# A change to a kernel

A Trainium2 kernel in raw Bass. Each change is traced through the code before it is run; then its result is given, and at the end why.

## The inputs

From the reference program:

~~~python
D_MODEL = 1024
BATCH = 1
SEQ = 256
DEPTH = 2
CTX_LEN = 256
GRID_W = 64
N_HEADS = 16
HEAD_DIM = D_MODEL // N_HEADS
D_FF = 2816
N_MIXERS = 2
NA_KH_MAX = 8
NA_KW = 16
NA_QC = 16
NA_KBW = 2 * NA_KW
CONV_W = 3
ROPE_BASE = 10000.0
N_MOD = 9
N_NA_LAYERS = (DEPTH + N_MIXERS - 1) // N_MIXERS
N_CONV_LAYERS = DEPTH // N_MIXERS
DN_ALPHA = (2.0 * DEPTH) ** 0.25
DN_BETA = (8.0 * DEPTH) ** -0.25
LN_EPS = 1e-6
N_META = 16
CHUNK = 128
PAD = CHUNK
ROPE_THETA = 10000.0
EPS = 1e-6
LB_FLOOR = 1e-30
RET_HEADS = 4
RET_DK = 128
RET_DV = 256
HG_HEADS = 8
HG_DK = 128
HG_DV = 128
DA_HEADS = 8
DA_DH = 64
DA_DV = 2 * DA_DH
N_BRANCH = 3
BRANCH_WIDTH = 1024
Q_BLOCK = 128
MASK_VALUE = -1e30
RET_QK_W = RET_HEADS * RET_DK
RET_V_W = RET_HEADS * RET_DV
HG_K_W = HG_HEADS * HG_DK
HG_V_W = HG_HEADS * HG_DV
DA_QK_W = DA_HEADS * 2 * DA_DH
DA_V_W = DA_HEADS * DA_DV
IN_WIDTH = sum(IN_SPLITS)
F32 = jnp.float32
_drawn_inputs = setup_inputs
def setup_inputs(seed=0):
    out = dict(first_inputs(seed))
    for name, value in second_inputs(seed + 1).items():
        if name != "x":
            out[name + "_2"] = value
    return out
def setup_inputs(seed=0):
    import zlib
    import numpy as np
    out = dict(_drawn_inputs(seed))
    spreads = {}
    factors = {'na_rpb': 26.951,
     'hg_lb_2': 13.119,
     'da_subln_g_2': 4.827,
     'norm_ffn_g_2': 2.842,
     'ffn_conv_b_2': 5.51,
     'norm_final_g_2': 8.114}
    for name, (base, spread) in spreads.items():
        noise = np.random.default_rng([zlib.crc32(name.encode()), seed]).standard_normal(out[name].shape)
        drawn = base * np.exp(spread * noise) if base else spread * noise
        out[name] = jnp.asarray(drawn.astype(out[name].dtype))
    for name, factor in factors.items():
        out[name] = (out[name] * factor).astype(out[name].dtype)
    return out
~~~

## The kernel

This version passes the check below. Parts that the changes do not touch are left out, as marked.

~~~python
from contextlib import ExitStack
import math
import numpy as np
import concourse.bass as bass
from concourse import mybir
F32 = mybir.dt.float32
F32R = mybir.dt.float32r
I32 = mybir.dt.int32
ALU = mybir.AluOpType
ACT = mybir.ActivationFunctionType
AX = mybir.AxisListType
P = 128
D = 1024
KT = D // P
F = 2816
FT = F // P
SEQ = 256
CTX = 256
N_META = 16
T1 = SEQ + CTX
T2 = N_META + SEQ
DEPTH = 2
PW = 512
UW = 256
NSLOT = 4
SHALLOW = ((0, 4), (4, 4))
DEEP = ((0, 4), (4, 4), (8, 4), (12, 4), (16, 3), (19, 3))
ADA = DEPTH * 9 * D // PW
# ... lines 29 to 35 stand in the diff
HH = 8
DH = 8
ALPHA = (2.0 * DEPTH) ** 0.25
EPS = 1e-6
IN_W = 13312
TURN = 4
# ... lines 42 to 44 left out
COLS = {}
_at = 0
for _name, _n in (("c", 2 * KT), ("ada_b", DEPTH * 9 * KT), ("ln_g", DEPTH * 3 * KT), ("ln_b", DEPTH * 3 * KT),
                  ("mix_g", DEPTH * KT), ("ffn_g", DEPTH * KT), ("final_g", KT), ("sc_w", 3 * KT),
                  ("conv_w", DEPTH * 3 * 2 * FT), ("conv_b", DEPTH * 2 * FT), ("hg_lb", DEPTH * KT),
                  ("subln", DEPTH), ("lam", DEPTH * 4)):
    COLS[_name] = _at
    _at += _n
NCOL = _at
# ... lines 54 to 116 left out
def gemm_steps(w):
    steps = []
    def add(name, units, src, layer=0, t0=0, T=SEQ, kch=SHALLOW, unroll=False):
        steps.append(dict(name=name, units=units, src=src, layer=layer, t0=t0, T=T, kch=kch, unroll=unroll))
    def plain(ap, col0=0):
        v = ap.rearrange("(k p) n -> p k n", p=P)
        def src(u, k0, nk):
# ... lines 124 to 127 left out
    def paired(ap, first, second):
        v = ap.rearrange("(k p) n -> p k n", p=P)
        def src(u, k0, nk):
# ... lines 131 to 155 left out
    for layer in range(DEPTH):
        w_in = w["w_in_2"][layer]
        for n, kinds in enumerate(((("store", 4, 0, 0), ("store", 4, 1024, 8), ("gate", 4, 2048, 16)),
# ... lines 159 to 161 left out
            for kind, units, at, tile in kinds:
# ... lines 163 to 168 left out
                steps[-1]["rope"] = {0: {1: (0, 1), 2: (2, 3), 3: (4, 5)}, 1024: {0: (6, 7)},
                                     7168: {u: (2 * u - 2, 2 * u - 1) for u in range(1, 8)}}.get(at, {})
                steps[-1]["values"] = {2048: 0, 6144: 1, 7168: 2}.get(at)
# ... lines 172 to 179 left out
        add("conv", FT, paired(w["w_ffn_in_2"][layer], 0, F), layer, t0=needed(layer), T=T2)
# ... lines 181 to 183 left out
    U, S = 0, 0
    for s in steps:
        s["U0"], s["S0"] = U, S
        U += s["units"]
        S += s["units"] * len(s["kch"])
    return steps, S
def part_hosts():
    return [S0 + x * n // parts for S0, n, parts in ADA_HOSTS for x in range(parts)]
HOST = part_hosts()
# ... lines 193 to 199 stand in the diff
    ctx = ExitStack()
    with ctx:
        def sem(name):
            return ctx.enter_context(nc.semaphore(name))
        base = 16512
        arena = nc.sbuf_usable_end - 64
        class Region:
            def __init__(self, at):
                self.at = at
            def take(self, name, shape, dt=F32):
                off = (self.at + 31) // 32 * 32
                size = 4 * int(np.prod(shape[1:]))
                self.at = off + size
                assert self.at <= arena, (name, self.at, arena)
                return nc.alloc_sbuf_tensor_at(name, shape, dt, offset=off)
        R = Region(base)
        raw = R.take("raw", [P, NSLOT, 4, UW])
        high = R.take("high", [P, NSLOT, 4, UW], F32R)
        low = R.take("low", [P, NSLOT, 4, UW], F32R)
        x_at = R.at
        X = R.take("X", [P, KT, T1])
        cols = R.take("cols", [P, NCOL])
# ... lines 222 to 226 left out
        rs_at = (R.at + 31) // 32 * 32
        RS = R.take("RS", [P, 2, T1])
        epsc = R.take("epsc", [P, 2])
        dst = R.take("dst", [P, 4, 4])
        common_end = R.at
        A = Region(common_end)
        XX = A.take("XX", [P, 2, KT, T1], F32R)
        XH, XL = XX[:, 0, :, :], XX[:, 1, :, :]
        xl_at = A.at - 4 * KT * T1
        ACC = Region(xl_at).take("ACC", [P, T1])
        inner = A.at
        GG = A.take("GG", [P, 2, FT, T1], F32R)
        GH, GL = GG[:, 0, :, :], GG[:, 1, :, :]
        GU = Region(inner).take("GU", [P, 4, T1])
        A2 = Region(inner)
        TC = A2.take("TC", [P, KT, T1])
        TQ = A2.take("TQ", [P, KT, T1])
        E1 = Region(A.at)
# ... lines 245 to 263 stand in the diff
        NV = A4.take("NV", [P, 4, D])
        NVT = A4.take("NVT", [P, KT, T1])
        TBZ = A4.take("TBZ", [P, NH * 6 * GRID_W + CTX])
        TB = TBZ[:, 0:NH * 6 * GRID_W].rearrange("p (h j c) -> p h j c", j=6, c=GRID_W)
        NT = Region(A4.at - 4 * (NH * 6 * GRID_W + CTX) - 4 * KT * T1)
        SB = NT.take("SB", [P, 4, T1])
        PT = NT.take("PT", [P, 4, T1])
        SB2 = Region(e1_at).take("SB2", [P, 2, T1])
        nst = A4.take("nst", [P, 6, 4])
        A5 = Region(inner + 2 * 4 * FT * T1 // 2)
        UP = A5.take("UP", [P, KT, SEQ + 2])
        CV = A5.take("CV", [P, KT, SEQ])
        A5.at = max(A5.at, e1_end)
        con2 = Region(arena // 32 * 32 - 4 * NC2 - 32).take("con2", [P, NC2])
        B = Region(common_end)
# ... lines 279 to 282 left out
        SQ = Region(nhl_at).take("SQ", [P, KT, T2])
# ... lines 284 to 291 left out
        MI = B.take("MI", [P, 24, T2])
        MJ = B.take("MJ", [P, 8, T2])
        MG = B.take("MG", [P, 8, T2])
        assert B.at <= arena - 4 * NC2 - 96
        QB = Region(oh_at).take("QB", [P, KT, T2])
        QB1 = Region(x_at).take("QB1", [P, KT, T2])
        DEC = Region(x_at).take("DEC", [P, 3 * RH, T2])
        GR1 = Region(x_at + 4 * KT * T2).take("GR1", [P, 6, T2])
        GR2 = Region(con1_at + 4 * P).take("GR2", [P, 2, T2])
        GR = Region(x_at).take("GR", [P, KT, T2])
        AM = Region(ol_at).take("AM", [P, KT, T2])
        B2 = Region(b_inner)
        G2H = B2.take("G2H", [P, FT, T2], F32R)
        G2L = B2.take("G2L", [P, FT, T2], F32R)
# ... lines 306 to 308 left out
        TN = Region(b_inner).take("TN", [P, KT, T2])
        PS = ctx.enter_context(nc.psum_tensor("PS", [P, 8, PW], F32))
# ... lines 311 to 313 left out
        s_bias = sem("bias_loaded")
        s_ones = sem("ones_set")
        s_raw = [sem(f"raw_slot{q}_loaded") for q in range(NSLOT)]
        s_part = [sem(f"ada_slot{q}_loaded") for q in range(len(parts_at))]
        s_raw0 = [sem(f"raw_first_panel{n}_loaded") for n in range(ADA_FIRST)]
# ... lines 319 to 325 stand in the diff
        s_added = sem("high_products_added")
        s_gb = sem("conv_hidden_ready")
        s_hh = sem("hidden_high")
        s_hl = sem("hidden_low")
        s_adarow = sem("ada_row_ready")
# ... lines 331 to 349 left out
        s_std = sem("standardised_halves")
        s_res = sem("residual_ready")
# ... lines 352 to 372 left out
        def ahead(s, i, p):
            nch = len(s["kch"])
            for c in range(nch):
                S = s["S0"] + 2 * nch * i + nch * p + c + NSLOT
                nk = s["kch"][c + NSLOT][1] if c + NSLOT < nch else 4
                yield S, slot_of(s, p, c), nk, not isinstance(S, int) or S < n_chunks
        def behind(eng, s, split, epilogue, second=None, between=None, after=None, ahead_of=None):
            def two(i, first=False):
                for p in range(2):
                    u = 2 * i + p
                    *early, (S_last, slot_last, nk_last, more) = ahead(s, i, p)
                    for S, slot, nk, wanted in early:
                        if wanted:
                            split(S, slot, nk)
                    if first and not p and between:
# ... lines 388 to 397 left out
            if not s.get("begun"):
# ... lines 399 to 405 left out
        def unit_of(S):
            s = next(s for s in reversed(steps) if s["S0"] <= S)
            return s["U0"] + (S - s["S0"]) // len(s["kch"])
        def previous(A):
            return next((B for B in range(A - 1, -1, -1) if part_slot[B] == part_slot[A]), None)
# ... lines 411 to 421 stand in the diff
        def flat(ap):
            return ap.rearrange("p a t -> p (a t)")
        def bc(ap, n):
            return bass.AP(ap.tensor, ap.offset, [ap.ap[0], [0, n], *ap.ap[1:]])
        def sm(name, c=0):
# ... lines 427 to 435 left out
        SUM_BANK, VAR_BANK, COL_BANK, ROW_BANK = 4, 5, 5, 6
        def bank(p, j, n=1):
            return PS[:, 2 * p + j:2 * p + j + n, :]
        def ones_pair(b, src, T, v):
            for k in (2 * v, 2 * v + 1):
                last = nc.tensor.matmul(PS[:, b, 0:T], ones[:], src[:, k, 0:T], start=(k == 0), stop=(k == KT - 1))
# ... lines 442 to 446 left out
        def row_acc(T):
            return ACC[:, T1 - T:T1]
        def ones_sum(dst, src, n):
            for k in range(n):
                last = nc.tensor.matmul(dst, ones[:], src[:, k, :], start=(k == 0), stop=(k == n - 1))
# ... lines 452 to 466 left out
        s_nrot = sem("na_rotated")
        s_nrc = sem("na_rope_cosine_parts")
        s_nr1 = sem("na_sin_part")
# ... lines 470 to 563 left out
        def tail_logs(act, layer, n, half):
# ... lines 565 to 572 left out
            src = PS[:, 2 + 2 * half:4 + 2 * half, :].rearrange("p b (h t) -> p (b h) t", h=2)
# ... lines 574 to 598 left out
        def values_pe(pe, s, n):
            t0, wd = CHUNKS[n]
            src = (MI[:, 8:16, :], MJ, MI[:, 16:24, :])[s["values"]]
# ... lines 602 to 615 left out
        def rope_pe(pe, s, tiles, freed):
            first = rope_first(s)
            rot = cc("rot_d" if s["at"] == 7168 else "rot_r", P)
            pe.wait_ge(s_free, freed)
            for u in tiles:
                if first + u >= 2:
                    pe.wait_ge(s_rope1, first + u - 1)
                nc.tensor.matmul(PS[:, 6 + u % 2, 0:T2], rot, MI[:, u, :], start=True, stop=True).then_inc(s_rot, 1)
        def rope_dve(dve, s, tiles):
            first = rope_first(s)
            sin = cc("sin_d" if s["at"] == 7168 else "sin_r")
            for u in tiles:
                dve.wait_ge(s_rot, first + u + 1)
                if u >= 2:
                    dve.wait_ge(s_rope2, first + u - 1)
                nc.vector.tensor_tensor(EX[:, u % 2, :], PS[:, 6 + u % 2, 0:T2], sin,
                                        ALU.mult).then_inc(s_rope1, 1)
            for u in tiles:
                dve.wait_ge(s_rope1, first + u + 1)
                dve.wait_ge(s_ropec, first + u + 1)
                nc.vector.tensor_tensor(MI[:, u, :], MI[:, u, :], EX[:, u % 2, :], ALU.add).then_inc(s_rope2, 1)
        def rope_pool(pool, s, n):
            first = rope_first(s)
            cos = cc("cos_d" if s["at"] == 7168 else "cos_r")
            for u in range(n):
                pool.wait_ge(s_rot, first + u + 1)
# ... lines 642 to 836 left out
        def da_act(act, layer, early_split, early_gate):
# ... lines 838 to 846 left out
            for t in range(DU + 7):
# ... lines 848 to 876 left out
                if t in DA_FILLS:
                    x = DA_FILLS.index(t)
                    if x % 2:
                        act.wait_ge(s_chunk, merge_step(layer, 2)["S0"] + x + 5)
# ... lines 881 to 1194 left out
        def hg_dve(dve, link, layer, early_split, early_gate):
# ... lines 1196 to 1210 left out
            def pick_level(n, c):
# ... lines 1212 to 1218 left out
                for t0, wd, src in parts:
                    src = src.rearrange("p a (h t) -> p (a h) t", t=wd)
# ... lines 1221 to 1297 left out
        def na_values_act(act, h):
            n, a = divmod(h, 2)
            act.wait_ge(s_nvt, h + 1)
            nc.scalar.copy(NV[:, n, a * PW:(a + 1) * PW], PS[:, SUM_BANK, :]).then_inc(s_nvc, 1)
# ... lines 1302 to 1319 left out
        def na_pe(pe, U_end):
# ... lines 1321 to 1325 left out
            for j in range(NU // 2 + 3):
                if j == 1:
                    pe.wait_ge(s_nvc, KT)
                    pe.wait_ge(s_mod, ADA // TURN)
# ... lines 1330 to 1459 left out
        def rms_act(act, m):
# ... lines 1461 to 1464 left out
            nc.scalar.activation(RS[:, 1, 0:T2], RS[:, 0, 0:T2], ACT.Exp, scale=-0.5).then_inc(s_rrd, 1)
# ... lines 1466 to 1469 left out
        def rms_dve(dve, m, name, layer):
# ... lines 1471 to 1476 left out
            for k in range(KT):
                out = s_rmod if m < 4 else s_modd_final
                nc.vector.scalar_tensor_tensor(TN[:, k, :], H[:, k, :], col(name, layer * KT + k),
                                               RS[:, 1, 0:T2], ALU.mult, ALU.mult).then_inc(out, 1)
# ... lines 1481 to 1486 left out
        def _(sp):
            def ada_src(n, c):
                layer, i = divmod(n, ADA // DEPTH)
                v = w["ada_w"][layer].rearrange("(k p) n -> p k n", p=P)
                return [v[:, 2 * c + x, PW * i:PW * i + PW] for x in range(2)]
            def load(dst, loaded, parts):
                for src, ks, ns in parts:
                    sp.dma_start(dst[:, ks, ns], src).then_inc(loaded, 16)
            def load_ada(dst, loaded, n, c):
                for x, src in enumerate(ada_src(n, c)):
                    d = dst[:, 2 * x:2 * x + 2, :].rearrange("p a n -> p (a n)")
                    sp.dma_start(d, src).then_inc(loaded, 16)
# ... lines 1499 to 1510 stand in the diff
                for c, (k0, nk) in enumerate(s["kch"]):
                    S, slot = S0 + c, slot_of(s, p, c)
                    if not isinstance(S, int) or S >= NSLOT:
                        sp.wait_ge(s_low, S + 1)
                    if not isinstance(S, int) or S:
                        load(raw[:, slot], s_raw[slot], s["src"](u, k0, nk))
                    for A in issued_after(S):
                        load_part(A)
            for n in (0, 2, 1, 3):
                if n == 1:
                    load(raw[:, 0], s_raw[0], steps[0]["src"](0, *SHALLOW[0]))
                for c in range(4):
                    load_ada(raw0[:, 4 * FIRST_PLACE[n] + c], s_raw0[n], n, c)
            for s in steps:
                nch = len(s["kch"])
                if rolled(s):
                    with sp.Fori(0, s["units"] // 2) as i:
                        for p in range(2):
                            load_unit(s, 2 * i + p, p, s["S0"] + nch * (2 * i + p))
                else:
                    for u in range(s["units"]):
                        load_unit(s, u, u % 2, s["S0"] + nch * u)
            sp.wait_ge(s_modd_final, KT)
            sp.dma_start(out_d, TN[:, :, N_META:T2]).then_inc(s_out, 16)
            sp.wait_ge(s_out, 16)
        @block.tensor
        def _(pe):
            for _ in range(4):
# ... lines 1539 to 1565 stand in the diff
                    pe.wait_ge(s_mod, t)
                else:
                    pe.wait_ge(s_mod0, 1)
                if pairs_done[0]:
                    pe.wait_ge(s_nr1, pairs_done[0])
                turns_done[0] = t + 1
                ada_fold().then_inc(s_adacols, 1)
            def ada_fold():
                for j in range(4):
                    last = nc.tensor.matmul(PS[:, COL_BANK, 2 * TURN * j:2 * TURN * (j + 1)],
                                            adarow[:, j * P:(j + 1) * P], con1[:, C1["fold"]:C1["fold"] + 2 * TURN],
# ... lines 1577 to 1579 left out
            for n in (0, 2, 1, 3):
# ... lines 1581 to 1584 left out
                for c in range(4):
                    ada_part(n, c)
            def early_chunk(s, x):
                u, c = divmod(x, 2)
                S, b = s["S0"] + x, early_bank(s["n"], u)
                pe.wait_ge(s_low, S + 5)
                if c == 0 and u and s["n"] == 1:
                    pe.wait_ge(s_logits, s["layer"] + 1)
                elif c == 0:
# ... lines 1594 to 1602 left out
                last.then_inc(s_chunk, 1)
            def early_piece(s, i):
# ... lines 1605 to 1607 left out
                pe.wait_ge(s_low, s["S0"] + x + 5)
# ... lines 1609 to 1617 left out
                if j:
                    last.then_inc(s_chunk, 1)
                elif c:
                    last.then_inc(s_filled, 1)
            for n_step, s in enumerate(steps):
# ... lines 1623 to 1635 left out
                def rows_ready(u, c, k_end):
# ... lines 1637 to 1640 left out
                    if len(s["kch"]) > 2:
                        pe.wait_ge(s_hl, s["hid0"] + 2 - FT + k_end)
                    if name == "add" and len(s["kch"]) == 2:
                        pe.wait_ge(s_yl, 2 * s["layer"] + c + 1)
                    if name == "res" and s["r"] == 1 and s["layer"]:
                        pe.wait_ge(s_hl, s["hid0"] + 2 * c)
                def gemm_unit(u, p, S, slot0):
                    kch = s["kch"]
                    for c, (k0, nk) in enumerate(kch):
                        pe.wait_ge(s_low, S + c + 5)
# ... lines 1651 to 1655 left out
                        slot = (slot0 + c) % NSLOT
                        for j in range(2):
                            if isinstance(S, int) and S + c == 0 and j == 1:
                                ada_columns(0)
                            out = bank(p, j)[:, :, t0:T].rearrange("p a n -> p (a n)")
                            for k in range(nk):
                                if name in ("glu", "v", "cgate") and (rolled(s) or not u) and j == 0:
                                    pe.wait_ge(s_xl, KT * norms + k0 + k + 1)
                                if s.get("after_rms") and (rolled(s) or not u) and j == 0 and k % 2 == 0:
                                    pe.wait_ge(s_rxl, 4 * (rmss - 1) + (k0 + k) // 2 + 1)
                                wh = high[:, slot, k, j * P:(j + 1) * P]
                                wl = low[:, slot, k, j * P:(j + 1) * P]
                                xh, xl = mh[:, k0 + k, t0:T], ml[:, k0 + k, t0:T]
                                begin, end = k0 + k == 0, c == len(kch) - 1 and k == nk - 1
                                if wide(s, u):
                                    two = bank(p, j).rearrange("p a (x n) -> p (a x) n", x=2)
                                    both = (XX if mh is XH else GG)[:, :, k0 + k, 0:T]
                                    if begin:
                                        nc.tensor.matmul(two, wh, both, start=True, stop=False)
                                        last = nc.tensor.matmul(out, wl, xh, start=False, stop=False)
                                    else:
                                        nc.tensor.matmul(out, wl, xh, start=False, stop=False)
                                        last = nc.tensor.matmul(two, wh, both, start=False, stop=end)
                                    continue
                                nc.tensor.matmul(out, wh, xh, start=begin, stop=False)
# ... lines 1681 to 1688 stand in the diff
                            na_values_pe(pe, s["halves"][u])
                def sum_pair(v):
                    pe.wait_ge(s_acc, 5 * (norms + 1))
                    nc.tensor.matmul(PS[:, SUM_BANK, 0:T], ones[:], row_acc(T), start=True, stop=False)
                    pe.wait_ge(s_free, s["U0"] + v + 3)
                    return ones_pair(SUM_BANK, X, T, v)
                U_end, nch = s["U0"] + s["units"], len(s["kch"])
                if rolled(s):
                    with pe.Fori(0, s["units"] // 2) as i:
                        for p in range(2):
                            gemm_unit(2 * i + p, p, s["S0"] + nch * (2 * i + p), slot_of(s, p, 0))
                else:
                    if s.get("norm") and norms == 0:
                        pe.wait_ge(s_ones, 1)
                    for u in range(s.get("begun", 0), s["units"]):
                        gemm_unit(u, u % 2, s["S0"] + nch * u, slot_of(s, u % 2, 0))
                        if s["U0"] + u - 1 in turn_unit:
                            ada_columns(turn_unit.index(s["U0"] + u - 1))
                        if s.get("at") == 9216 and u == 1:
                            lambda_pe(pe, s["layer"])
                        if s.get("at") == 7168 and u == 0:
                            pe.wait_ge(s_lame, s["layer"] + 1)
                        if s.get("values") is not None and u < 3:
                            values_pe(pe, s, u)
                        if u in s.get("rope", ()):
                            rope_pe(pe, s, s["rope"][u], s["U0"] + u + 2)
                if s.get("norm"):
                    sum_pair(3).then_inc(s_sum, 1)
                    keep_busy(pe, 3)
                    if norms == 0:
                        pe.wait_ge(s_mod, sum(U is None or U + 1 < U_end for U in turn_unit))
# ... lines 1720 to 1759 left out
        def _(act):
            norms = rmss = 0
            def split_high(S, slot, nk):
                act.wait_ge(s_raw[slot], 8 * (S - slot) + 32)
                act.wait_ge(s_chunk, S + 1)
                nc.scalar.copy(high[:, slot, 0:nk, :], raw[:, slot, 0:nk, :]).then_inc(s_high, 1)
# ... lines 1766 to 1778 left out
            def residual_rows(m, T):
                for k in range(KT):
                    if m < 5 and k % 4 == 0:
                        act.wait_ge(s_std, 2 * m + k // 4 + 1)
                    dst = X[:, k, 0:T] if m < 5 else H[:, k, N_META:T2]
                    nc.scalar.activation(dst, TC[:, k, 0:T], ACT.Identity, bias=sm("xb")[:, k:k + 1],
                                         scale=sm("xg")[:, k:k + 1]).then_inc(s_res, 1)
# ... lines 1786 to 1790 left out
            nc.scalar.activation(scf[:, 0:2 * KT], cin, ACT.Sigmoid).then_inc(s_silu, 1)
# ... lines 1792 to 1799 left out
            def early_sigmoid(u, s):
# ... lines 1801 to 1811 left out
                act.wait_ge(s_chunk, s["S0"] + 2 * u + 6)
                nc.scalar.activation(merge_room(s["n"], u), PS[:, b:b + 2, 0:T2], ACT.Sigmoid).then_inc(s_act, 1)
            def early_logits(s):
                b = early_bank(1, 0)
                act.wait_ge(s_chunk, s["S0"] + 6)
                nc.scalar.copy(merge_room(1, 0), PS[:, b:b + 2, 0:T2]).then_inc(s_logits, 1)
            for n_step, s in enumerate(steps):
                name, T = s["name"], s["T"]
                def epilogue(u, p):
                    U = s["U0"] + u
                    done = s["S0"] + len(s["kch"]) * (u + 1) + 4
                    if name == "glu" and wide(s, u):
                        act.wait_ge(s_chunk, done)
                        ps = bank(p, 0, 2).rearrange("p a (x n) -> p a x n", x=2)
                        nc.scalar.copy(gate_sums(p), ps[:, :, 1, :]).then_inc(s_act, 1)
                    elif name == "glu":
                        act.wait_ge(s_hl, s["hid0"] + u + 1)
                        act.wait_ge(s_chunk, done)
                        nc.scalar.activation(SG[:, p:p + 1, 0:T], bank(p, 0)[:, :, 0:T],
                                             ACT.Sigmoid).then_inc(s_act, 1)
                    elif name == "cgate":
                        act.wait_ge(s_chunk, done)
                        act.wait_ge(s_free, U + 1)
                        nc.scalar.copy(SG[:, p:p + 1, 0:T], bank(p, 0)[:, :, 0:T]).then_inc(s_act, 1)
                    elif name in ("gate", "mgate"):
                        act.wait_ge(s_chunk, done)
# ... lines 1838 to 1840 left out
                    elif name == "forget":
                        act.wait_ge(s_chunk, done)
# ... lines 1843 to 1846 left out
                    elif name == "conv":
                        if not isinstance(u, int) or u:
                            conv_high(u - 1, 1 - p)
                        act.wait_ge(s_chunk, done)
# ... lines 1851 to 1859 left out
                def second(u, p):
                    U = s["U0"] + u
                    if name == "glu":
                        act.wait_ge(s_free, U + 3)
                        if wide(s, u):
                            act.wait_ge(s_hl, s["hid0"] + u + 1)
# ... lines 1866 to 1868 left out
                        nc.scalar.copy(GH[:, bass.ds(u, 1), 0:T], SG[:, p:p + 1, 0:T]).then_inc(s_hh, 1)
                    elif name == "bgate":
                        act.wait_ge(s_free, U + 3)
                        nc.scalar.copy(GH[:, bass.ds(2 * u, 2), 0:T],
                                       SG[:, p, :].rearrange("p (a t) -> p a t", a=2)).then_inc(s_hh, 1)
# ... lines 1874 to 1879 left out
                if name == "cgate":
                    act.wait_ge(s_hl, s["hid0"] + 2)
# ... lines 1882 to 1909 left out
                if s.get("norm"):
# ... lines 1911 to 1919 left out
                    nc.scalar.activation(RS[:, 1, 0:T], RS[:, 0, 0:T], ACT.Exp, scale=-0.5).then_inc(s_rdev, 1)
# ... lines 1921 to 1929 left out
                    if norms == 6:
                        act.wait_ge(s_res, 6 * KT + KT)
# ... lines 1932 to 1936 left out
                if s.get("rms"):
# ... lines 1938 to 1954 left out
        def _(dve):
            chain = [0]
            def link(ins):
                chain[0] += 1
                ins.then_inc(s_chain, 1)
                dve.wait_ge(s_chain, chain[0])
            norms = rmss = 0
            for _ in range(4):
                dve.sem_inc(s_low, 1)
            for _ in range(2):
                dve.sem_inc(s_free, 1)
            def split_low(S, slot, nk):
# ... lines 1967 to 1972 stand in the diff
                return [mod[:, c, at + x * KT:at + (x + 1) * KT] for x in range(3)]
            def columns(m):
                layer, r = divmod(m, 3)
                ng = layer * 3 + r - 1
# ... lines 1977 to 1982 left out
            def norm_vectors(m):
                if m < 5:
                    dve.wait_ge(s_mod, (6 * (m + 1) + 3) // TURN + 1)
                    columns(m + 1)
                al = ALPHA if m < 5 else 1.0
# ... lines 1988 to 1994 stand in the diff
                for k in range(4 * hf, 4 * hf + 4):
                    for c in range(T // SEQ):
                        t = slice(c * SEQ, (c + 1) * SEQ)
                        last = nc.vector.tensor_scalar(TQ[:, k, t], src[:, k, t], sm("ag", c)[:, k:k + 1],
# ... lines 1999 to 2005 left out
            def scaled(k, T):
                for c in range(T // SEQ):
                    t = slice(c * SEQ, (c + 1) * SEQ)
                    last = nc.vector.scalar_tensor_tensor(TQ[:, k, t], TC[:, k, t], sm("ag", c)[:, k:k + 1],
                                                          RS[:, 1, t], ALU.mult, ALU.mult)
# ... lines 2011 to 2018 left out
            def first_columns(hf):
                k = slice(4 * hf, 4 * hf + 4)
                for c in range(2):
                    shift, scale, _ = vectors(0, c)
                    nc.vector.tensor_scalar(sm("ag", c)[:, k], scale[:, k], 1.0, None, ALU.add)
# ... lines 2024 to 2032 stand in the diff
                    ada_rows(turn_unit.index(U))
                if U - 1 in turn_unit:
                    ada_modulation(turn_unit.index(U - 1))
            def ada_modulation(t):
                dve.wait_ge(s_adacols, t + 1)
                ada_biased(t, slice(0 if t else 1, TURN, 1 if t else 2)).then_inc(s_mod, 1)
            def ada_biased(t, panels):
                parts = PS[:, COL_BANK, 0:8 * TURN].rearrange("p (j x c) -> p c x j", j=4, c=2)
                at = slice(4 * TURN * t, 4 * TURN * (t + 1))
                bias = col("ada_b", 4 * TURN * t, 4 * TURN).rearrange("p (x j) -> p x j", j=4)
# ... lines 2043 to 2047 left out
            nc.vector.memset(ones[:], 1.0).then_inc(s_ones, 1)
            nc.vector.memset(SCW[:], 0.0).then_inc(s_sc4, 1)
            dve.wait_ge(s_silu, 1)
            dve.wait_ge(s_sc4, 1)
            cin = cols[:, COLS["c"]:COLS["c"] + 2 * KT].rearrange("p (c k) -> p c k", c=2)
# ... lines 2053 to 2058 stand in the diff
            ada_biased(0, slice(0, TURN, 2)).then_inc(s_mod0, 1)
            dve.wait_ge(s_mod0, 1)
            first_columns(0)
            dve.wait_ge(s_tokens, 48)
            modulated(0, X, T1)
            split_low(0, 0, 4)
            x_low(0, 0, T1)
# ... lines 2066 to 2070 left out
            modulated(1, X, T1)
            x_low(0, 1, T1)
            for S in range(2, NSLOT):
                split_low(S, S, 4)
            def early_low(x, s):
                split_low(s["S0"] + NSLOT + x, x, 4)
# ... lines 2077 to 2083 left out
            for n_step, s in enumerate(steps):
# ... lines 2085 to 2087 left out
                def epilogue(u, p):
                    U = s["U0"] + u
                    done = s["S0"] + len(s["kch"]) * (u + 1) + 4
# ... lines 2091 to 2096 left out
                    elif name == "res":
                        dve.wait_ge(s_chunk, done)
                        if u == 0:
                            dve.wait_ge(s_res, KT * (norms + 1))
# ... lines 2101 to 2116 left out
                    elif name in ("q", "k", "v"):
                        dve.wait_ge(s_chunk, done)
# ... lines 2119 to 2124 left out
                    elif name == "cgate":
# ... lines 2126 to 2130 left out
                        for tap in range(3):
                            w_tap = col("sc_w", tap * KT + u)
                            x = UP[:, f, tap:tap + SEQ]
                            if tap == 0:
                                ins = nc.vector.tensor_scalar(CV[:, f, :], x, w_tap, None, ALU.mult)
                            else:
                                ins = nc.vector.scalar_tensor_tensor(CV[:, f, :], x, w_tap, CV[:, f, :],
                                                                     ALU.mult, ALU.add)
                            ins.then_inc(s_mid, 1)
                            dve.wait_ge(s_mid, s["mid0"] + 3 * u + tap + 1)
                    elif name == "bgate":
                        dve.wait_ge(s_chunk, done)
                        dve.wait_ge(s_hl, s["hid0"] + u + 1)
# ... lines 2144 to 2146 left out
                    elif name == "store":
                        dve.wait_ge(s_chunk, done)
# ... lines 2149 to 2161 left out
                    elif name == "branch":
                        dve.wait_ge(s_chunk, done)
# ... lines 2164 to 2171 left out
                    elif name == "add":
                        dve.wait_ge(s_chunk, done)
# ... lines 2174 to 2176 left out
                    elif name == "conv":
                        for j in range(2):
# ... lines 2179 to 2181 left out
                            for tap in (1, 0):
                                sh = 2 - tap
                                c = CB[:, 2 * p + j:2 * p + j + 1, sh:T2]
                                ins = nc.vector.scalar_tensor_tensor(
                                    c, ps[:, :, 0:T2 - sh], col("conv_w", (3 * s["layer"] + tap) * 2 * FT + ft), c,
                                    ALU.mult, ALU.add)
                                if tap == 1:
                                    ins.then_inc(s_mid, 1)
                                    dve.wait_ge(s_mid, s["mid0"] + 4 * u + (1, 3)[j])
                                else:
                                    ins.then_inc(s_mid if j == 0 else s_free, 1)
                def second(u, p):
# ... lines 2194 to 2199 left out
                    elif name == "conv":
# ... lines 2201 to 2204 left out
                        dve.wait_ge(s_hl, s["hid0"] + u + 1)
# ... lines 2206 to 2246 left out
                if s.get("norm"):
# ... lines 2248 to 2257 left out
                    if m < 5:
                        dve.wait_ge(s_mod, (6 * (m + 1) + 5) // TURN + 1)
# ... lines 2260 to 2265 left out
                    if m < 5:
# ... lines 2267 to 2272 left out
                        for hf in range(2):
                            standardise(hf).then_inc(s_std, 1)
# ... lines 2275 to 2297 left out
        def _(pool):
            pool.sem_inc(s_hl, 1)
            pool.sem_inc(s_hl, 1)
            pool.dma_start(cols[:], cols_d).then_inc(s_tokens, 16)
# ... lines 2302 to 2306 left out
            for k in range(KT):
                nc.gpsimd.tensor_scalar(X[:, k, :], X[:, k, :], ALPHA, None, ALU.mult).then_inc(s_res, 1)
            pool.dma_start(rpb_skew, bass.AP(rpb_d.tensor, 0, [[0, GRID_W], [RPB_W, NH * 7], [1, RPB_W]])
                           ).then_inc(s_skew_out, 16)
            def hidden_low(s, u, p):
# ... lines 2312 to 2323 left out
                nc.gpsimd.tensor_tensor(out, x, h.bitcast(F32), ALU.subtract).then_inc(s_hl, 1)
            def add_rows(s, n):
                acc = row_acc(s["T"])
                for k in range(1, 6):
# ... lines 2328 to 2331 left out
                    before = X[:, 0, 0:s["T"]] if k == 1 else acc
                    nc.gpsimd.tensor_tensor(acc, before, X[:, k, 0:s["T"]], ALU.add).then_inc(s_acc, 1)
# ... lines 2334 to 2341 left out
            for s in steps:
# ... lines 2343 to 2357 left out
                if s["name"] == "res" and s["layer"] == 0 and s["r"] == 0:
# ... lines 2359 to 2361 left out
                    for j in range(6):
                        pool.wait_ge(s_free, U_end + 3 + j // 2)
                        for rp in range(2):
                            src = bass.AP(rpb_skew.tensor, (1 - rp + j) * RPB_W + GRID_W - 1,
                                          [[NH * 7 * RPB_W - 1, GRID_W], [7 * RPB_W, NH], [1, GRID_W]])
                            pool.dma_start(TB[64 * rp:64 * rp + 64, :, j, :], src).then_inc(s_bias, 16)
# ... lines 2368 to 2383 left out
def kernel(**inputs):
# ... lines 2385 to 2389 left out
    def rows(x):
# ... lines 2391 to 2393 left out
    cols = np.concatenate([
# ... lines 2395 to 2413 left out
~~~

## The check

Each version is built for the chip and then run in the instruction-level simulator with its race detector on. The run must end, and the outputs must be finite and agree with the reference within bounds. A version can fail by a data race, a semaphore race, a deadlock, NaN or inf, wrong values, a read of memory that it has not written, or a refusal by the build. The simulator fills memory that was never written with NaN and refuses most reads of bytes that still belong to an earlier tile.

## Change 1, to the kernel above

~~~diff
--- before.py
+++ after.py
@@ -29,7 +29,8 @@
 ADA_FIRST = 4
 FIRST_PLACE = (0, 2, 1, 3)
 ADA_PARTS = 4 * (ADA - ADA_FIRST)
-ADA_HOSTS = ((0, 32, 80), (44, 24, 24), (68, 16, 24))
+ADA_HOSTS = ((2, 12, 16), (14, 10, 16), (24, 10, 16), (34, 6, 8), (45, 38, 72))
+ADA_BOTH = 10
 NH, HD = 16, 64
 GRID_W, GRID_H = 64, SEQ // 64
 RH = 4
@@ -193,7 +194,7 @@
 def ada_parts(S):
     return [A for A in range(ADA_PARTS) if HOST[A] == S] if isinstance(S, int) else ()
 def turn_host(t):
-    return HOST[4 * TURN * t - 1]
+    return min(HOST[4 * TURN * t - 1] + 2, 83)
 RPB_W = 128
 def two_block_kernel(nc, w, tokens, meta, cols_d, const1_d, const2_d, rpb_d, rpb_skew, out_d):
     steps, n_chunks = gemm_steps(w)
@@ -245,19 +246,30 @@
         e1_at = (A.at + 31) // 32 * 32
         SG = E1.take("SG", [P, 2, T1])
         SC0 = 2 * (TURN - 1)
-        SCW = E1.take("SCW", [P, KT, SC0 + 32])
         adarow = E1.take("adarow", [P, T1])[:]
+        acc2 = E1.take("acc2", [P, PW])
+        scw_at = E1.at
+        acc3 = E1.take("acc3", [P, PW])
+        SCW = Region(scw_at).take("SCW", [P, KT, SC0 + 32])
+        ONEW = E1.take("ONEW", [P, 2 * TURN + 31])
+        silu = E1.take("silu", [P, 2 * KT])
         e1_end = E1.at
         A3 = Region(inner)
         raw0 = A3.take("raw0", [P, 4 * ADA_FIRST, 4, UW])
         scf = A3.take("scf", [P, 4 * 2 * KT])
+        both_at = inner + 4 * T1 * 16
+        acc_both = Region(both_at).take("acc_both", [P, TURN, PW])
         parts_at = [Region(at).take(f"part{q}", [P, 4, UW]) for q, at in enumerate(
-            [inner + 4 * T1 * f for f in (16, 18, 20, FT + 16, FT + 18, FT + 20)]
-            + [inner + 4 * T1 * 2 * FT - 4 * 4 * UW])]
-        parts_at += [Region(e1_at).take("part_sg", [P, 4, UW]), Region(rs_at).take("part_rs", [P, 4, UW])]
-        TAIL, PSG, PRS = 6, 7, 8
-        part_slot = [A % 6 if A < 80 else (PSG, PRS)[A % 2] if A < 104 else (PSG, TAIL)[A % 2]
-                     for A in range(ADA_PARTS)]
+            [inner + 4 * T1 * f for f in (20, FT + 20, FT + 18, FT + 16)]
+            + [common_end + 4 * T1 * f for f in (0, 2, 4, 6, KT + 1, KT + 3, KT + 5)]
+            + [inner + 4 * T1 * (2 * FT - 2), inner, inner + 4 * T1 * 2])]
+        ROWS, TAIL, TOP = range(4, 11), 11, (12, 13)
+        part_slot = [A % 4 if HOST[A] < 32 else A % 2 if HOST[A] < 44 else
+                     ROWS[A % 7] if HOST[A] < 68 else 11 + A % 3 for A in range(ADA_PARTS)]
+        def ada_acc(t, x, c):
+            if c:
+                return acc_both[:, x, :]
+            return (acc2, acc3)[x - 2][:] if x > 1 else (RS if t < 5 else SG)[:, x, :]
         A4 = Region(inner)
         NQ = A4.take("NQ", [P, KT, SEQ])
         NK = A4.take("NK", [P, KT, T1])
@@ -319,7 +331,9 @@
         s_high = sem("high_chunks")
         s_low = sem("low_chunks")
         s_chunk = sem("chunks_multiplied")
-        s_ada = sem("ada_parts_multiplied")
+        s_ada = sem("first_ada_parts_multiplied")
+        s_adak = sem("ada_parts_accumulated")
+        s_adasum = sem("ada_panels_summed")
         s_free = sem("units_evacuated")
         s_act = sem("act_epilogue")
         s_mid = sem("dve_epilogue_steps")
@@ -411,11 +425,12 @@
         issue = []
         for A in range(ADA_PARTS):
             before = previous(A)
-            due = HOST[before] + 4 if before is not None else {PSG: 47, PRS: 47, TAIL: 71}.get(part_slot[A], 1)
+            due = HOST[before] + 4 if before is not None else 3 + part_slot[A] if HOST[A] < 44 else 48 if HOST[A] < 68 else 71
             issue.append(max([due] + issue[-1:]))
         assert all(at <= HOST[A] + 4 for A, at in enumerate(issue))
         def issued_after(S):
             return [A for A in range(ADA_PARTS) if issue[A] == S] if isinstance(S, int) else ()
+        sum_after = {turn_host(t): t for t in range(1, ADA // TURN)}
         turn_unit = [None] + [unit_of(turn_host(t)) for t in range(1, ADA // TURN)]
         def col(name, n=0, w=1):
             return cols[:, bass.ds(COLS[name] + n, w)]
@@ -1499,12 +1514,14 @@
             def load_part(A):
                 slot, before = part_slot[A], previous(A)
                 if before is not None:
-                    sp.wait_ge(s_ada, 4 * ADA_FIRST + before + 1)
-                elif slot == PSG:
-                    sp.wait_ge(s_hl, FT + 2)
+                    sp.wait_ge(s_adak, before + 1)
+                elif slot in ROWS:
+                    sp.wait_ge(s_chunk, steps[1]["S0"] + 4)
                 elif slot == TAIL:
                     sp.wait_ge(s_chunk, steps[2]["S0"] + 4)
-                elif slot < 3:
+                elif slot in TOP:
+                    sp.wait_ge(s_res, KT + 4)
+                elif slot == 0:
                     sp.wait_ge(s_ada, 4 * ADA_FIRST)
                 load_ada(parts_at[slot], s_part[slot], ADA_FIRST + A // 4, A % 4)
             def load_unit(s, u, p, S0):
@@ -1539,27 +1556,29 @@
                 pe.sem_inc(s_chunk, 1)
             norms = rmss = 0
             def ada_part(n, c):
-                t, x = divmod(n, TURN)
-                if n < ADA_FIRST:
-                    src = raw0[:, 4 * FIRST_PLACE[n] + c]
-                    if c == 0:
-                        pe.wait_ge(s_raw0[n], 128)
-                    rows, first, final = ROW_BANK + n % 2, n < 2, n >= 2
-                else:
-                    A = 4 * (n - ADA_FIRST) + c
-                    src = parts_at[part_slot[A]]
-                    pe.wait_ge(s_part[part_slot[A]], 32 * part_slot[:A + 1].count(part_slot[A]))
-                    if x == 0 and c == 0:
-                        pe.wait_ge(s_adarow, max(1, t - 1))
-                    rows, first, final = ROW_BANK + t % 2, x == 0, x == TURN - 1
+                src = raw0[:, 4 * FIRST_PLACE[n] + c]
+                if c == 0:
+                    pe.wait_ge(s_raw0[n], 128)
+                rows, first, final = ROW_BANK + n % 2, n < 2, n >= 2
                 for y in range(2):
                     k = 2 * c + y
                     h, g = divmod(k, 4)
                     last = nc.tensor.matmul(PS[32 * g:32 * g + 32, rows, :],
-                                            SCW[:, k, SC0 - 2 * x:SC0 - 2 * x + 32],
+                                            SCW[:, k, SC0 - 2 * n:SC0 - 2 * n + 32],
                                             src[:, 2 * y:2 * y + 2, :].rearrange("p a n -> p (a n)"),
                                             start=(first and h == 0), stop=(final and h == 1))
                 last.then_inc(s_ada, 1)
+            def ada_sum(t):
+                pe.wait_ge(s_adak, 4 * TURN * t)
+                pe.wait_ge(s_adarow, max(1, t - 1))
+                for c in range(2):
+                    for x in range(TURN):
+                        both = TURN * t + x < ADA_BOTH
+                        if both or not c:
+                            last = nc.tensor.matmul(PS[32 * x:32 * x + 32, ROW_BANK + t % 2, :],
+                                                    ONEW[:, 2 * (TURN - x) - 1 - c:2 * (TURN - x) + 31 - c], ada_acc(t, x, c),
+                                                    start=not c, stop=bool(c) or not both)
+                last.then_inc(s_adasum, 1)
             def ada_columns(t):
                 pe.wait_ge(s_adarow, t + 1)
                 if t:
@@ -1681,8 +1700,8 @@
                                 nc.tensor.matmul(out, wh, xl, start=False, stop=False)
                                 last = nc.tensor.matmul(out, wl, xh, start=False, stop=end)
                         last.then_inc(s_chunk, 1)
-                        for A in ada_parts(S + c):
-                            ada_part(ADA_FIRST + A // 4, A % 4)
+                        if isinstance(S, int) and S + c in sum_after:
+                            ada_sum(sum_after[S + c])
                         if not rolled(s) and c == 0 and u in s.get("pairs", ()):
                             na_rope_pe(pe, s["pairs"][u])
                         if not rolled(s) and c == 1 and u in s.get("halves", ()):
@@ -1967,6 +1986,28 @@
                 dve.wait_ge(s_high, S + 1)
                 nc.vector.tensor_tensor(low[:, slot, 0:nk, :], raw[:, slot, 0:nk, :],
                                         high[:, slot, 0:nk, :].bitcast(F32), ALU.subtract).then_inc(s_low, 1)
+                for A in ada_parts(S - NSLOT if isinstance(S, int) else S):
+                    ada_accumulate(A)
+            def ada_accumulate(A):
+                n, c = ADA_FIRST + A // 4, A % 4
+                t, x = divmod(n, TURN)
+                slot = part_slot[A]
+                dve.wait_ge(s_part[slot], 32 * part_slot[:A + 1].count(slot))
+                if x == 0 and c == 0 and t > 1:
+                    dve.wait_ge(s_adasum, t - 1)
+                for y in range(2):
+                    k = 2 * c + y
+                    src = flat(parts_at[slot][:, 2 * y:2 * y + 2, :])
+                    for e in range(2 if n < ADA_BOTH else 1):
+                        acc, factor = ada_acc(t, x, e), silu[:, KT * e + k:KT * e + k + 1]
+                        if k == 0:
+                            ins = nc.vector.tensor_scalar(acc, src, factor, None, ALU.mult)
+                        else:
+                            ins = nc.vector.scalar_tensor_tensor(acc, src, factor, acc, ALU.mult, ALU.add)
+                        if y == 0 or e < (n < ADA_BOTH):
+                            link(ins)
+                ins.then_inc(s_adak, 1)
+                dve.wait_ge(s_adak, A + 1)
             def vectors(m, c):
                 layer, r = divmod(m, 3)
                 at = 9 * KT * layer + 3 * r * KT
@@ -1988,7 +2029,7 @@
                 link(nc.vector.tensor_scalar(sm("xg"), col("ln_g", m * KT, KT), al, None, ALU.mult))
                 link(nc.vector.tensor_scalar(sm("xb"), col("ln_b", m * KT, KT), al, None, ALU.mult))
             def gates(m):
-                for c in range(2 if m < 2 else 1):
+                for c in range(2 if m < 1 else 1):
                     link(nc.vector.tensor_scalar(sm("gate", c), vectors(m, c)[2], 0.5 if m % 3 != 1 else 1.0, None,
                                                  ALU.mult))
             def modulated(hf, src, T):
@@ -2024,9 +2065,11 @@
                     last = nc.vector.tensor_copy(sm("ab", c)[:, k], shift[:, k])
                 link(last)
             def ada_rows(t):
-                dve.wait_ge(s_ada, 4 * TURN * (t + 1))
                 if t:
+                    dve.wait_ge(s_adasum, t)
                     dve.wait_ge(s_adacols, t)
+                else:
+                    dve.wait_ge(s_ada, 4 * TURN)
                 nc.vector.tensor_copy(adarow, PS[:, ROW_BANK + (t % 2 if t else 1), :]).then_inc(s_adarow, 1)
             def ada_turns(U):
                 if U in turn_unit:
@@ -2053,6 +2096,9 @@
             sig = scf[:, 0:2 * KT].rearrange("p (c k) -> p c k", c=2)
             for c in range(2):
                 nc.vector.tensor_tensor(SCW[:, :, SC0 + c], cin[:, c, :], sig[:, c, :], ALU.mult).then_inc(s_sc4, 1)
+            link(nc.vector.tensor_tensor(silu[:], cols[:, COLS["c"]:COLS["c"] + 2 * KT], scf[:, 0:2 * KT], ALU.mult))
+            link(nc.vector.memset(ONEW[:], 0.0))
+            link(nc.vector.memset(ONEW[:, 2 * TURN - 1:2 * TURN], 1.0))
             dve.wait_ge(s_ada, 2 * TURN)
             nc.vector.tensor_copy(adarow, PS[:, ROW_BANK, :]).then_inc(s_row0, 1)
             dve.wait_ge(s_col0, 1)
~~~

### Trace

1. The diff, in order.
- `ADA_HOSTS` becomes five groups; `ADA_BOTH = 10` is new.
- `turn_host` is two chunks later, capped at 83.
- `acc2`, `acc3` (sharing bytes with `SCW`), `ONEW`, `silu` and `acc_both` are new; the part slots move; `ada_acc` uses RS or SG for x<2.
- `s_adak` and `s_adasum` are new; the issue rule and the `load_part` waits change.
- `ada_part` serves only the first four panels; `ada_sum` is new, in banks 6 and 7.
- `split_low` calls `ada_accumulate`; `gates` computes context only for m=0; `ada_rows` waits on `s_adasum`; `silu` and `ONEW` are set.

2. Counts. ADA is 36, so ADA_PARTS is 128 = 16+16+16+8+72. HOST[15]=13, HOST[31]=23, HOST[47]=33, HOST[63]=48, HOST[79]=57, HOST[95]=65, HOST[111]=74, HOST[127]=82. The turn hosts are 15, 25, 35, 50, 59, 67, 76, 83. Glu holds chunks 0..43, res 44..67, and the next two steps 68..75 and 76..83. The turn units are 7, 12, 17, 23, 24, 25, 30, 33, all distinct.

3. Arithmetic. Does folding still hit its rows? The one in `ONEW` is at column 7. The window starts at `2*(TURN-x)-1-c`: 7 for (0,0), 6 for (0,1), 1 for (3,0), 0 for (3,1). The widest ends at 39, the width of `ONEW`. The one lands in column 2x+c, so the sum over 128 partitions goes to row 32x+2x+c. The former rows were 32g+2x+c, and the fold adds over g. Other rows receive finite zeros. `silu` has the order of `cin` times `sig`, the product that `SCW` holds.

4. PSUM flags. c=0 starts each quadrant; c=1 adds to it. The Trainium skill's PSUM page clears bits per bank and 32-partition quadrant, so the four starts do not disturb each other. `max(1, t-1)` on `s_adarow` covers the copy of turn t-2; for t=1 and 2 the first-turn copies cover banks 7 and 6.

5. DVE chain. For n<10, both y=0 operations and the y=1, e=0 one are linked, and the last increments `s_adak` and is awaited. For n>=10, y=0 is linked and y=1 carries `s_adak`. Every accumulator read-after-write thus has a semaphore. k=0 uses `tensor_scalar`, so stale accumulator contents are not read. `ONEW` and `silu` are linked before any part, and the PE reads `ONEW` after `s_adak`.

6. Can accumulation deadlock with PE? Part A runs inside `split_low(HOST[A]+4)`, which needs only chunk HOST[A]. Turn 1: PE after chunk 15 wants `s_adak` 16, from split 17, which needs chunk 13. The last: chunk 83 wants 128, from split 86, needing chunk 82, an early split of unit 33.

7. The reverse wait, `s_adasum >= t-1`. A=16: split 18 waits for the sum after chunk 15, same unit. A=64: HOST 49, split 53, waits for chunk 50, whose bank was freed by unit 21. A=80: split 61 waits for chunk 59. A=96: HOST 66, split 70, waits for chunk 67. A=112: HOST 74, split 78, waits for chunk 76, one unit ahead. That unit reuses the bank of unit 28, whose epilogue precedes split 78 in the printed shape of `two`. The rest of that epilogue is left out; nothing printed makes a cycle.

8. Loads. A=0..3 issue at 3, 4, 5, 6 against limits 6, 6, 7, 8. A=46 replaces 44 (HOST 31): issue 35, limit 36. A=47: issue 36, limit 37. A=56 issues at 48, limit 49. A=100 issues at 71, limit 72. Reload waits `before + 1` are met by the split whose raw chunk was loaded just before.

9. Early aliases. `raw0` is 65536 bytes, GG rows 0..31. Slot 0 (rows 20,21) waits for `s_ada` 16. `acc_both` (rows 16..19) is first written after `ada_rows(0)` has taken `s_ada` 16 if the left-out lines keep that call first. Slots 1..3 are rows 42, 40, 38, above `raw0` and `scf`. `acc3` over `SCW` is first written at A=12, after the same PE reads.

10. Collision with the hidden tiles? Slots 2 and 3 (GL 16..19) are last used by HOST 31, split 35, in unit 15; GL 16 is written by unit 16. Slots 0 and 1 (rows 20,21) end at split 43 in unit 19, before unit 20. `acc_both` is last read after chunk 25, before GH 16. These close through `s_chunk` and `s_free`.

11. RS and SG. RS is used for t<5 and last read after chunk 50, before the norm. SG is first written at A=64 in split 53, behind chunk 49. That chunk waited `s_hl` for all hidden tiles, so the SG readers are finished. SG stays in use to chunk 83, one chunk past the last for which `part_sg` occupied it before.

12. ROWS over XX. Rows 0..7 and 9..14; ACC is row 8. Loading waits `s_chunk` 48, all of glu multiplied. The last such part has HOST 67, split 71, ahead of the norm's new XX contents.

13. TOP is GG rows 0..3, the bytes of TC 0..3 and later NQ. `s_res >= KT+4` means four residual rows are written, so TC 0..3 was consumed by ACT, and by DVE's `standardise` before that. NQ: the `s_xl` wait names `v` as first step after the norm, so v takes 68..75. If q is third (84 on), its first write follows split 86. The step list is left out; the cap at 83 fits that order.

14. Would SP's stop at `s_res` 12 hold up the norm? Chunk 71 is already loaded and the norm needs 67, so only a residual placed behind split 72 would hang; its call is not printed.

15. Context gates. Panels 0..9 cover shifts and scales of m=0 and 1 and the gate of m=0. Context values beyond are finite bias only, and `gates` no longer asks for them at m=1.

16. Space. E1 grows by 512+512+39+16-304 = 775 words, about 3.1 KiB. The total depends on left-out takes and `sbuf_usable_end`, so it cannot be formed.

17. Weighing. No certain fault was met. The riskiest access is the TOP load over TC rows and NQ, closed by `sp.wait_ge(s_res, KT + 4)` and the early split of chunk 86. Next come the norm ordering on ACT and the space total. The forecast is that the version passes.

Verdict before the run: it passes the check (chance of passing: 70 in 100).

### Result

The version passed the check. It also gave the right result on a Trainium2 chip.

## Why change 1 passed

A near version failed with a data race:

~~~text
RaceCondition: Single-core race (core 0)
WRITE(RS_58) without proper synchronization with prior op WRITE(part14_91) that updates ada_slot14_loaded to 176, but this WRITE only waited on ada_slot14_loaded >= 160. The prior op is SDMA packets on HWDGE queue of SP (qSPDynamicHW) engines 0,1,2,3,4,5,6,7,8,9,10,11,12,13,14,15 (#444 on engine 0).
Prior Instruction I-775 :  SP DMACopy wait:S[ada_parts_accumulated]>=120 out=[dt.float32@part14_91_set:[[1024, 128], [1, 512]]] in=[dt.float32@ada_w_dram_set+16523264:[[9216, 128], [1, 512]]] queue=qSPDynamicHW mode=Copy oob_is_err=True cce_op=AluOpType.bypass single_packet=False ant_dge_precooked=True  update:S[ada_slot14_loaded]+=16
[cut]
~~~

From that version to this one:

~~~diff
--- before.py
+++ after.py
@@ -263,8 +263,8 @@
             [inner + 4 * T1 * f for f in (20, FT + 20, FT + 18, FT + 16)]
             + [common_end + 4 * T1 * f for f in (0, 2, 4, 6, KT + 1, KT + 3, KT + 5)]
-            + [inner + 4 * T1 * (2 * FT - 2), inner, inner + 4 * T1 * 2, rs_at])]
-        HIDDEN, ROWS, TAIL, TOP, PRS = range(4), range(4, 11), 11, (12, 13), 14
+            + [inner + 4 * T1 * (2 * FT - 2), inner, inner + 4 * T1 * 2])]
+        ROWS, TAIL, TOP = range(4, 11), 11, (12, 13)
         part_slot = [A % 4 if HOST[A] < 32 else A % 2 if HOST[A] < 44 else
-                     ROWS[A % 7] if HOST[A] < 68 else 11 + A % 4 for A in range(ADA_PARTS)]
+                     ROWS[A % 7] if HOST[A] < 68 else 11 + A % 3 for A in range(ADA_PARTS)]
         def ada_acc(t, x, c):
             if c:
@@ -1522,6 +1522,4 @@
                 elif slot in TOP:
                     sp.wait_ge(s_res, KT + 4)
-                elif slot == PRS:
-                    sp.wait_ge(s_std, 2)
                 elif slot == 0:
                     sp.wait_ge(s_ada, 4 * ADA_FIRST)
~~~

The place where it could most easily break is RS, because the norm writes it too. Here `ada_acc` uses RS only for x < 2 and `t < 5`. Its last reader is `ada_sum(4)`, after chunk 50, while the norm follows chunk 67. No part is loaded there, since `part_slot` ends in `11 + A % 3`.

The near version had `rs_at` as slot 14, chosen by `11 + A % 4` once HOST is at least 68. Its parts are A = 103, 107, 111, 115, 119, 123, 127. The message's wait for 120 accumulated parts is `before + 1` with before = 119, so the load is A = 123, the sixth. Its first DMA raises the count from 160 to 176. The RS write had waited only for 160, the five earlier parts. `sp.wait_ge(s_std, 2)` ordered the slot's first load behind one norm step; nothing ordered a later RS write behind this DMA. The instruction writing RS is cut from the message, so its identity is open.

The rule comes from the message. The Trainium skill's DMA page agrees that only the full completion count shows that data has landed. The earlier kernel also loaded parts into RS, but only for HOST 45 to 67 (odd A from 81 to 103), ahead of the norm.

The trace in hindsight. Step 11 decided it: RS is "last read after chunk 50, before the norm", which the near version's late slot broke.

Step 10 is false in "last used by HOST 31, split 35": A = 44, with HOST 31, sits in slot 0. Slots 2 and 3 end with A = 42 and 43, HOST 30, split 34, still in unit 15.

Step 9 left the first `acc_both` write conditional, though A = 0 waits for `s_part[0]`, whose load waits for `s_ada` 16.

Step 16 is slightly off in "about 3.1 KiB": 775 words are 3100 bytes, about 3.0 KiB.

Steps 7, 13, 14 and 16 rested on left-out lines: the epilogue's remainder, the step order, the residual call and the space total. The pass settles these for this build and simulated run.

To carry over. When load slots or accumulators are placed over a buffer that a norm also writes, check the last load and last read in each slot against the next write by the owner, since a wait before the slot's first load does not order the owner's next write behind the later loads.
